# A change to a kernel

A Trainium2 kernel in Tile for eight cores. Each change is traced through the code before it is run; then its result is given, and at the end why.

## The inputs

From the reference program:

~~~python
D_MODEL = 1024
BATCH = 1
SEQ = 256
DEPTH = 2
HEAD_DIM = 64
A_HEADS = 8
B_HEADS = 4
C_HEADS = 4
A_WIDTH = A_HEADS * HEAD_DIM
B_WIDTH = B_HEADS * HEAD_DIM
C_WIDTH = C_HEADS * HEAD_DIM
MIX_WIDTH = A_WIDTH + B_WIDTH + C_WIDTH
MOBA_BLOCK = 256
MOBA_TOPK = 3
MOBA_QCHUNK = 128
RET_CHUNK = 256
MLSTM_CHUNK = 128
PAD_MULT = 256
CONV_K = 4
RMS_EPS = 1e-6
HEAD_NORM_EPS = 1e-5
ROPE_BASE = 10000.0
SPLIT_SIZES = [A_WIDTH] * 4 + [B_WIDTH] * 4 + [C_WIDTH] * 5 + [C_HEADS, C_HEADS]
N_IN = sum(SPLIT_SIZES)
kernel_name = "hymba_style_moba_retention_mlstm_trunk"
_drawn_inputs = setup_float32
def setup_float32(seed: int = 0) -> dict:
    key = jax.random.key(0)
    ks = jax.random.split(key, 12)
    f32 = jnp.float32
    x = jax.random.normal(ks[0], (BATCH, SEQ, D_MODEL), f32)
    norm_w = 1.0 + 0.02 * jax.random.normal(ks[1], (DEPTH, D_MODEL), f32)
    w_in = jax.random.normal(ks[2], (DEPTH, D_MODEL, N_IN), f32) * D_MODEL ** -0.5
    conv_w = jax.random.normal(ks[3], (DEPTH, CONV_K, 2 * C_WIDTH), f32) * CONV_K ** -0.5
    conv_b = 0.02 * jax.random.normal(ks[4], (DEPTH, 2 * C_WIDTH), f32)
    i_bias = 0.1 * jax.random.normal(ks[5], (DEPTH, C_HEADS), f32)
    f_bias = jnp.linspace(3.0, 6.0, C_HEADS, dtype=f32)[None, :] + 0.1 * jax.random.normal(ks[6], (DEPTH, C_HEADS), f32)
    gate_bias = jnp.concatenate([i_bias, f_bias], axis=-1)
    ret_norm_w = 1.0 + 0.02 * jax.random.normal(ks[7], (DEPTH, B_WIDTH), f32)
    mlstm_norm_w = 1.0 + 0.02 * jax.random.normal(ks[8], (DEPTH, C_WIDTH), f32)
    w_out = jax.random.normal(ks[9], (DEPTH, MIX_WIDTH, D_MODEL), f32) * MIX_WIDTH ** -0.5
    final_norm_w = 1.0 + 0.02 * jax.random.normal(ks[10], (D_MODEL,), f32)
    return {"x": x, "norm_w": norm_w, "w_in": w_in, "conv_w": conv_w, "conv_b": conv_b,
            "gate_bias": gate_bias, "ret_norm_w": ret_norm_w, "mlstm_norm_w": mlstm_norm_w,
            "w_out": w_out, "final_norm_w": final_norm_w}
def setup_float32(seed=0):
    import zlib
    import numpy as np
    out = dict(_drawn_inputs(seed))
    spreads = {}
    factors = {'conv_b': 5.166, 'ret_norm_w': 5.813, 'mlstm_norm_w': 7.318, 'final_norm_w': 2.912}
    for name, (base, spread) in spreads.items():
        noise = np.random.default_rng([zlib.crc32(name.encode()), seed]).standard_normal(out[name].shape)
        drawn = base * np.exp(spread * noise) if base else spread * noise
        out[name] = __import__('jax').numpy.asarray(drawn.astype(out[name].dtype))
    for name, factor in factors.items():
        out[name] = (out[name] * factor).astype(out[name].dtype)
    return out
def setup_inputs():
    return {k: jnp.asarray(v).astype(jnp.bfloat16) for k, v in setup_float32(0).items()}
~~~

## The kernel

This version passes the check below.

~~~python
import math
import numpy as np
import concourse.bass as bass
from concourse import mybir
BF = mybir.dt.bfloat16
F32 = mybir.dt.float32
ALU = mybir.AluOpType
ACTF = mybir.ActivationFunctionType
AX = mybir.AxisListType
GROUPS = [list(range(8))]
NEG = -1.0e30
def input_shard_spec():
    eight = ("core_a", "core_b", "hbm")
    return {"w_out": (None, None, eight), "final_norm_w": (eight,)}
def _tables():
    cb = np.zeros((8, 128, 512), np.float32)
    fl = np.zeros((8, 128, 12), np.float32)
    theta = 1.0 / (10000.0 ** np.linspace(0.0, 1.0, 32))
    ang = np.arange(256)[None, :] * theta[:, None]
    cos, sin = np.cos(ang), np.sin(ang)
    cos64 = np.concatenate([cos, cos], 0)
    sin64 = np.concatenate([sin, -sin], 0)
    for r in range(8):
        slope = 2.0 ** (-(r + 1))
        fl[r, 64, 8:12] = (-slope, 0.0, 0.0, 1.0)
        fl[r, 65, 8:12] = (0.0, 1.0, slope, 0.0)
        if r < 4:
            cb[r, :, 0:256] = np.concatenate([cos64, cos64], 0)
            cb[r, :, 256:512] = np.concatenate([sin64, sin64], 0)
            fl[r, :, 1] = 1.0
            fl[r, :, 3] = 20.0
            fl[r, :, 7] = math.log(2.0 ** (5.0 + r) - 1.0)
        else:
            fl[r, :, 0] = 1.0
            fl[r, :, 2] = 0.5
            fl[r, :, 5] = 2.0
    return cb, fl
def kernel(tc, ins, outs):
    import ml_dtypes
    nc = tc.nc
    x, w_in, w_out = ins["x"], ins["w_in"], ins["w_out"]
    out = outs[0]
    V, S, G, T = nc.vector, nc.scalar, nc.gpsimd, nc.tensor
    cb_np, fl_np = _tables()
    cb_d = nc.inline_tensor(cb_np.astype(ml_dtypes.bfloat16), name="cb_tab")
    fl_d = nc.inline_tensor(fl_np, name="fl_tab")
    ENG = mybir.EngineType
    with (
        tc.sbuf_pool(name="const", bufs=1) as cp,
        tc.sbuf_pool(name="work", bufs=2) as wp,
        tc.psum_pool(name="psum", bufs=1) as pp,
        tc.manual_schedule(engines={ENG.PE, ENG.DVE, ENG.Activation, ENG.SP}),
    ):
        def bank(i, dt=F32):
            return pp.tile([128, 512 if dt == F32 else 1024], dt, name=f"bank{i}", tag=f"bank{i}")
        xs = [cp.tile([128, 1024], BF, name=f"xs{b}") for b in range(2)]
        nrow = cp.tile([16, 128], BF, name="nrow")
        crow = cp.tile([16, 128], BF, name="crow")
        fl = cp.tile([128, 12], F32, name="fl")
        gb8 = cp.tile([128, 2, 8], BF, name="gb8")
        fw = cp.tile([128, 128], BF, name="fw")
        cb = cp.tile([128, 512], BF, name="cb")
        xown = cp.tile([128, 2, 128], BF, name="xown")
        Wt = [cp.tile([128, 8, 584], BF, name=f"w{l}") for l in range(2)]
        Wo = [cp.tile([128, 8, 128], BF, name=f"wo{l}") for l in range(2)]
        wv = [w_in[l].rearrange("(k p) n -> p k n", p=128) for l in range(2)]
        wgr = [cp.tile([128, 8, 8], BF, name=f"wgr{l}") for l in range(2)]
        crowf = cp.tile([16, 512], BF, name="crowf")
        onesf = cp.tile([128, 128], F32, name="onesf")
        V.memset(onesf[:], 1.0)
        zrow = cp.tile([128, 256], F32, name="zrow")
        V.memset(zrow[:], 0.0)
        onesb = cp.tile([128, 256], BF, name="onesb")
        V.memset(onesb[:], 1.0)
        hrow = cp.tile([4, 256], BF, name="hrow")
        V.memset(crow[:], 0.0)
        identf = cp.tile([128, 128], F32, name="identf")
        G.affine_select(out=identf[:], in_=onesf[:], pattern=[[1, 128]], compare_op=ALU.is_equal, fill=0.0, base=0, channel_multiplier=-1)
        tri = cp.tile([128, 128], BF, name="tri")
        G.affine_select(out=tri[:], in_=onesb[:, 0:128], pattern=[[1, 128]], compare_op=ALU.is_ge, fill=0.0, base=0, channel_multiplier=-1)
        ntri = cp.tile([128, 128], BF, name="ntri")
        G.tensor_scalar(out=ntri[:], in0=tri[:], scalar1=-1.0, scalar2=1.0, op0=ALU.mult, op1=ALU.mult)
        nones = cp.tile([128, 128], BF, name="nones")
        V.memset(nones[:], -1.0)
        cmask = cp.tile([128, 128], BF, name="cmask")
        G.affine_select(out=cmask[:], in_=zrow[:, 0:128], pattern=[[-1, 128]], compare_op=ALU.is_ge, fill=NEG, base=0, channel_multiplier=1)
        iot = cp.tile([128, 256], F32, name="iot")
        G.iota(iot[64:66, :], pattern=[[1, 256]], base=0, channel_multiplier=0, allow_small_or_imprecise_dtypes=True)
        qkx = [cp.tile([66, 256], BF, name=f"qkx{h}") for h in range(2)]
        maskE = cp.tile([128, 128], F32, name="maskE")
        G.affine_select(out=maskE[:], in_=zrow[:, 0:128], pattern=[[1, 128]], compare_op=ALU.is_ge, fill=1.0e30, base=0, channel_multiplier=-1)
        def piece(l, c0, off, n=64):
            nc.sync.dma_start(out=Wt[l][:, :, c0:c0 + n], in_=wv[l][:, :, off if isinstance(off, slice) else bass.ds(off, n)])
        def load_wo(l):
            for h in range(2):
                nc.sync.dma_start(out=Wo[l][64 * h:64 * h + 64], in_=w_out[l, 512 * h:512 * h + 512, :].rearrange("(r p) n -> p r n", p=64))
        nc.sync.dma_start(out=xs[0][:], in_=x[0, 0:128, :])
        spid = nc.sync.partition_id()
        S.dma_start(out=nrow[:], in_=ins["norm_w"].rearrange("l (k p) -> (l k) p", p=128))
        S.dma_start(out=xs[1][:], in_=x[0, 128:256, :])
        S.preload_act_table_set("natural_log_exp_and_others")
        st = spid // 4
        ubase = nc.sync.snap(spid * 64 + st * 768 + 2048)
        piece(0, 128, ubase)
        nc.sync.dma_start(out=fl[:], in_=fl_d[bass.ds(spid, 1)].rearrange("o p n -> p (o n)"))
        nc.sync.dma_start(out=gb8[:], in_=ins["gate_bias"][:, :].unsqueeze(0).to_broadcast([128, 2, 8]))
        with nc.allow_non_contiguous_dma(reason="gate columns"):
            nc.sync.dma_start(out=wgr[0][:], in_=wv[0][:, :, 4352:4360])
        piece(0, 192, ubase + 256)
        G.dma_start(out=crowf[0:8, :], in_=ins["conv_w"].rearrange("l j c -> (l j) c"))
        G.dma_start(out=crowf[8:10, :], in_=ins["conv_b"][:, :])
        ugate = nc.sync.snap(spid * 64 + st * 1024 + 2816)
        abase = nc.sync.snap(spid * 64)
        vpid = nc.vector.partition_id()
        vc = nc.vector.snap(vpid % 4)
        vc64 = nc.vector.snap((vpid % 4) * 64)
        vn1 = nc.vector.snap(vpid + 8)
        G.dma_start(out=hrow[0:2, :], in_=ins["ret_norm_w"][:, :])
        G.dma_start(out=hrow[2:4, :], in_=ins["mlstm_norm_w"][:, :])
        nc.sync.dma_start(out=cb[:], in_=cb_d[bass.ds(spid, 1)].rearrange("o p n -> p (o n)"))
        piece(0, 0, abase)
        piece(0, 64, abase + 512)
        piece(0, 448, ubase + 512)
        piece(0, 512, ubase + 768)
        piece(0, 384, abase + 1024)
        piece(0, 320, ugate)
        piece(0, 256, abase + 1536)
        load_wo(0)
        nc.sync.dma_start(out=xown[:], in_=x[0].rearrange("(b p) d -> p b d", p=128)[:, :, bass.ds(spid * 128, 128)])
        def warm(n, cols=256):
            wps = bank(7)
            for _ in range(n):
                T.matmul(wps[:, 0:cols], lhsT=onesb[:, 0:128], rhs=onesb[:, 0:cols], start=True, stop=True)
        eps6 = cp.tile([128, 1], F32, name="eps6")
        V.memset(eps6[:], 1e-6)
        eps5 = cp.tile([128, 1], F32, name="eps5")
        V.memset(eps5[:], 1e-5)
        yU = cp.tile([128, 2, 128], F32, name="yU")
        V.memset(yU[:], 0.0)
        pexp = cp.tile([128, 2], F32, name="pexp")
        V.memset(pexp[:], -0.5)
        pbs = [cp.tile([128, 260], BF, name=f"pb{l}") for l in range(2)]
        for l in range(2):
            V.memset(pbs[l][:, 0:4], 0.0)
        vt = [cp.tile([128, 2, 130], BF, name=f"v{l}") for l in range(2)]
        identb = cp.tile([128, 128], BF, name="identb")
        V.tensor_copy(identb[:], identf[:])
        ident = identb[:]
        permb = cp.tile([128, 128], BF, name="permb")
        pv = permb[:].rearrange("p (g h c) -> p g h c", g=2, h=2)
        iv = identf[:].rearrange("p (g h c) -> p g h c", g=2, h=2)
        V.tensor_copy(pv[:, :, 0, :], iv[:, :, 1, :])
        V.tensor_copy(pv[:, :, 1, :], iv[:, :, 0, :])
        perm = permb[:]
        warm(8)
        ncp = bank(6, BF)
        T.transpose(ncp[:, 0:16], nrow[:, :], ident[0:16, 0:16])
        ncol = cp.tile([128, 16], F32, name="ncol")
        V.tensor_copy(ncol[:], ncp[:, 0:16])
        hT0 = cp.tile([128, 8, 256], BF, name="hT0")
        ss0 = cp.tile([128, 2], F32, name="ss0")
        tps = [[(bank(2, BF), 0), (bank(3, BF), 4)], [(bank(4, BF), 0), (bank(5, BF), 4), (bank(1, BF), 6)]]
        for b in range(2):
            junk = wp.tile([128, 1024], BF, name="junk")
            S.activation(junk[:], xs[b][:], ACTF.Square, accum_out=ss0[:, b:b + 1])
        def tp(b, k, n=1):
            p, k0 = [g for g in tps[b] if g[1] <= k][-1]
            return p[:, (k - k0) * 128:(k - k0 + n) * 128]
        def tposes(b):
            for k in range(8):
                T.transpose(tp(b, k), xs[b][:, k * 128:(k + 1) * 128], ident)
        def evac(b, k0, k1):
            V.tensor_tensor(out=hT0[:, k0:k1, b * 128:(b + 1) * 128], in0=tp(b, k0, k1 - k0).rearrange("p (k t) -> p k t", t=128),
                            in1=ncol[:, k0:k1].unsqueeze(2).to_broadcast([128, k1 - k0, 128]), op=ALU.mult)
        def evac_act(b, k):
            S.activation(hT0[:, k, b * 128:(b + 1) * 128], tp(b, k), ACTF.Copy, scale=ncol[:, k:k + 1])
        def wgate(l):
            V.tensor_scalar(out=Wt[l][:, :, 576:578], in0=wgr[l][:].rearrange("p k (a c) -> p k a c", a=2)[:, :, :, bass.ds(vc, 1)].rearrange("p k a c -> p k (a c)"), scalar1=fl[:, 0:1], scalar2=None, op0=ALU.mult)
        def rs_from(dst, src, eps, scale):
            S.activation(dst, src, ACTF.Ln, bias=eps[:], scale=scale)
            S.activation(dst, dst, ACTF.Exp, scale=-0.5)
        gb = cp.tile([128, 2, 2], F32, name="gb")
        dg = cp.tile([128, 2, 5, 128], BF, name="dg")
        ccol = cp.tile([128, 10], F32, name="ccol")
        cols = cp.tile([128, 16], F32, name="cols")
        nw1 = cp.tile([128, 1], F32, name="nw1")
        hwu = cp.tile([128, 2], F32, name="hwu")
        hcol = cp.tile([128, 4], F32, name="hcol")
        hsel = cp.tile([4, 128], BF, name="hsel")
        V.memset(hsel[:, 0:64], 0.0)
        tposes(0)
        evac(0, 0, 4)
        tposes(1)
        evac(0, 4, 8)
        warm(6)
        rc0 = cp.tile([128, 2], F32, name="rc0")
        evac_act(1, 6)
        S.activation(rc0[:], ss0[:], ACTF.Ln, bias=eps6[:], scale=1.0 / 1024.0)
        evac_act(1, 7)
        S.activation(rc0[:], rc0[:], ACTF.Exp, scale=-0.5)
        evac(1, 0, 4)
        wgate(0)
        evac(1, 4, 6)
        RB0 = cp.tile([128, 256], F32, name="RB0")
        tab = cp.tile([128, 2, 256], BF, name="tab")
        def diags(l, js):
            for j in js:
                c = ccol[:, 8 + l:9 + l] if j == 4 else ccol[:, 4 * l + j:4 * l + j + 1]
                G.tensor_scalar(out=dg[:, l, j, :], in0=ident, scalar1=c, scalar2=1.0, op0=ALU.mult, op1=ALU.mult)
        def dgv(l, js):
            for j in js:
                c = ccol[:, 8 + l:9 + l] if j == 4 else ccol[:, 4 * l + j:4 * l + j + 1]
                V.tensor_scalar(out=dg[:, l, j, :], in0=ident, scalar1=c, scalar2=None, op0=ALU.mult)
        def mktab(l):
            V.tensor_scalar(out=tab[:, l, :], in0=cb[:, 0:256], scalar1=ccol[:, 4 * l + 3:4 * l + 4], scalar2=None, op0=ALU.add)
        def consts_b():
            h2 = wp.tile([128, 2], F32, name="h2")
            G.tensor_scalar(out=hwu[:], in0=hcol[:, 0:2], scalar1=fl[:, 1:2], scalar2=0.5, op0=ALU.mult, op1=ALU.mult)
            G.tensor_scalar(out=h2[:], in0=hcol[:, 2:4], scalar1=fl[:, 0:1], scalar2=0.5, op0=ALU.mult, op1=ALU.mult)
            G.tensor_tensor(out=hwu[:], in0=hwu[:], in1=h2[:], op=ALU.add)
        def make_layer(l, hT, RB, rc):
            w = Wt[l]
            t = {}
            B2 = [128, 2, 64]
            def sb(name, shape, dt=F32):
                t[name] = wp.tile(shape, dt, name=name)
                return t[name]
            def proj(dst, c0, ks=range(8)):
                for k in ks:
                    T.matmul(dst, lhsT=w[:, k, c0:c0 + 128], rhs=hT[:, k, :], start=(k == 0), stop=(k == 7))
            def gates(b):
                t[f"gp{b}"] = bank(3 if b else 0)
                for k in range(8):
                    T.matmul(t[f"gp{b}"][:, 0:2], lhsT=hT[:, k, b * 128:(b + 1) * 128], rhs=w[:, k, 576:578], start=(k == 0), stop=(k == 7))
            def if2(b):
                if b == 0:
                    sb("if2", [128, 2, 2])
                V.scalar_tensor_tensor(out=t["if2"][:, b, :], in0=t[f"gp{b}"][:, 0:2], scalar=rc[:, b:b + 1], in1=gb[:, l, :], op0=ALU.mult, op1=ALU.add)
            def af():
                i = t["if2"]
                af = sb("af", [128, 2])
                V.scalar_tensor_tensor(out=af[:], in0=i[:, :, 1], scalar=-1.0, in1=i[:, :, 1], op0=ALU.mult, op1=ALU.max)
                S.activation(af[:], af[:], ACTF.Exp, scale=-1.0)
                S.activation(af[:], af[:], ACTF.Ln, bias=1.0)
            def set0():
                S.preload_act_table_set("exp_and_others")
            def set6():
                S.preload_act_table_set("natural_log_exp_and_others")
            def ihl():
                h = sb("ih", [128, 2, 2], BF)
                V.tensor_copy(h[:, 0, :], t["if2"][:, :, 0])
                V.tensor_tensor(out=h[:, 1, :], in0=t["if2"][:, :, 0], in1=h[:, 0, :], op=ALU.subtract)
            def lf():
                h, f = sb("lh", [128, 2, 2], BF), sb("lf", [128, 2])
                V.scalar_tensor_tensor(out=h[:, 0, :], in0=t["if2"][:, :, 1], scalar=0.0, in1=t["af"][:], op0=ALU.min, op1=ALU.subtract)
                V.scalar_tensor_tensor(out=f[:], in0=t["if2"][:, :, 1], scalar=0.0, in1=t["af"][:], op0=ALU.min, op1=ALU.subtract)
            def lf2():
                V.tensor_tensor(out=t["lh"][:, 1, :], in0=t["lf"][:], in1=t["lh"][:, 0, :], op=ALU.subtract)
            def abi():
                t["ab"] = p = bank(4)
                for b in range(2):
                    for j in range(2):
                        T.matmul(p[:, b * 128:(b + 1) * 128], lhsT=t["ih"][:, j, b:b + 1].to_broadcast([128, 128]), rhs=ident, start=(j == 0 and b == 0), stop=False)
            def abf():
                p, h = t["ab"], t["lh"]
                for j in range(2):
                    last = j == 1
                    T.matmul(p[:, 0:128], lhsT=h[:, j, 0:1].to_broadcast([128, 128]), rhs=ntri[:], start=False, stop=False)
                    T.matmul(p[:, 128:256], lhsT=h[:, j, 0:1].to_broadcast([128, 128]), rhs=nones[:], start=False, stop=False)
                    T.matmul(p[:, 128:256], lhsT=h[:, j, 1:2].to_broadcast([128, 128]), rhs=ntri[:], start=False, stop=last)
            def fp():
                t["fp"] = p = bank(0)
                h = t["lh"]
                for j in range(2):
                    T.matmul(p[:, 0:2], lhsT=tri[:], rhs=h[:, j, :], start=(j == 0), stop=False)
                for j in range(2):
                    T.matmul(p[:, 1:2], lhsT=onesb[:, 0:128], rhs=h[:, j, 0:1], start=False, stop=(j == 1))
            def ac():
                V.tensor_tensor(out=sb("ac", [128, 2])[:], in0=t["if2"][:, :, 0], in1=t["fp"][:, 0:2], op=ALU.subtract)
            def fc():
                V.tensor_scalar(out=sb("fc", [128, 2])[:], in0=t["fp"][:, 0:2], scalar1=-1.0, scalar2=math.log(2.0), op0=ALU.mult, op1=ALU.add)
            def scan():
                V.tensor_tensor_scan(out=sb("mx", [128, 384])[:, 0:256], data0=t["ab"][:, 0:256], data1=zrow[:], initial=0.0, op0=ALU.max, op1=ALU.max)
            def mrow():
                h = sb("mh", [1, 2, 256], BF)
                S.copy(h[:, 0, :], t["mx"][0:1, 0:256])
                G.tensor_tensor(out=h[:, 1, :], in0=t["mx"][0:1, 0:256], in1=h[:, 0, :], op=ALU.subtract)
            def mp():
                t["mp"] = p = bank(7)
                for b in range(2):
                    for j in range(2):
                        T.matmul(p[:, b:b + 1], lhsT=t["mh"][:, j, b * 128:(b + 1) * 128], rhs=onesb[0:1, 0:1], start=(b == 0 and j == 0), stop=(b == 1 and j == 1))
            def masks():
                mx = t["mx"]
                V.tensor_tensor(out=mx[:, 256:384], in0=mx[:, 128:256], in1=maskE[:], op=ALU.add)
                G.tensor_tensor(out=mx[:, 0:128], in0=mx[:, 0:128], in1=maskE[:], op=ALU.add)
            def exps():
                et = sb("et", [128, 384])
                S.activation(et[:, 256:384], t["mx"][:, 256:384], ACTF.Exp, bias=t["ac"][:, 1:2], scale=-1.0)
                S.activation(et[:, 0:256], t["mx"][:, 0:256], ACTF.Exp, bias=t["ac"][:, 0:1], scale=-1.0)
            def flo():
                f = sb("flo", [128, 2])
                for b in range(2):
                    S.activation(f[:, b:b + 1], t["mp"][:, b:b + 1], ACTF.Exp, scale=-1.0, bias=t["fc"][:, b:b + 1])
            def pu(ks):
                if 0 in ks:
                    t["pu"] = bank(1)
                proj(t["pu"][:, 0:256], 128, ks)
            def pb():
                V.tensor_tensor(out=pbs[l][:, 4:260], in0=t["pu"][:, 0:256], in1=RB[:], op=ALU.mult)
            def upre():
                t["up"] = p = bank(3)
                T.matmul(p[:, 0:256], lhsT=dg[:, l, 4, :], rhs=onesb[:, 0:256], start=True, stop=False)
            def conv3():
                p = t["up"]
                for j in range(3 if l else 4):
                    T.matmul(p[:, 0:256], lhsT=dg[:, l, j, :], rhs=pbs[l][:, 1 + j:257 + j], start=False, stop=False)
            def conv():
                p = t["up"]
                T.matmul(p[:, 0:256], lhsT=ident, rhs=t["pc"][:], start=False, stop=False)
                T.matmul(p[:, 0:256], lhsT=perm, rhs=t["psn"][:], start=False, stop=True)
            def eu():
                S.activation(sb("eu", [128, 256])[:], t["up"][:, 0:256], ACTF.Tanh, bias=fl[:, 3:4], scale=fl[:, 2:3])
            def quku():
                V.scalar_tensor_tensor(out=sb("qu", [64, 256], BF)[:], in0=t["eu"][0:64], scalar=1.0, in1=t["up"][0:64, 0:256], op0=ALU.add, op1=ALU.mult)
                V.scalar_tensor_tensor(out=sb("ku", [64, 256], BF)[:], in0=t["eu"][64:128], scalar=1.0, in1=t["up"][64:128, 0:256], op0=ALU.add, op1=ALU.mult)
            def su():
                t["su"] = p = bank(0)
                T.matmul(p[:, 0:256], lhsT=t["ku"][:, 0:128], rhs=t["qu"][:], start=True, stop=True)
                T.matmul(p[:, 256:384], lhsT=t["ku"][:, 128:256], rhs=t["qu"][:, 128:256], start=True, stop=True)
            def pa(ks):
                if 0 in ks:
                    t["pa"] = bank(5)
                proj(t["pa"][:, 0:256], 0, ks)
            def qa():
                t["qa"] = qkx[0]
                V.scalar_tensor_tensor(out=t["qa"][0:64, :], in0=t["pa"][0:64, 0:256], scalar=0.125, in1=RB[0:64, :], op0=ALU.mult, op1=ALU.mult)
            def ka():
                t["ka"] = qkx[1]
                V.tensor_tensor(out=t["ka"][0:64, :], in0=t["pa"][64:128, 0:256], in1=RB[64:128, :], op=ALU.mult)
            def sam():
                t["sa"] = p = bank(1)
                T.matmul(p[:, 0:128], lhsT=ident, rhs=cmask[:], start=True, stop=False)
                T.matmul(p[:, 256:384], lhsT=ident, rhs=cmask[:], start=False, stop=False)
            def sa():
                p, q, k = t["sa"], t["qa"], t["ka"]
                T.matmul(p[:, 0:128], lhsT=q[:, 0:128], rhs=k[:, 0:128], start=False, stop=False)
                for i in range(2):
                    T.matmul(p[:, 128 + 128 * i:256 + 128 * i], lhsT=q[:, 128:256], rhs=k[:, 128 * i:128 * i + 128], start=False, stop=(i == 1))
            def nm():
                n = sb("nm", [128, 2])
                V.tensor_reduce(out=n[:, 0:1], in_=t["sa"][:, 0:128], axis=AX.X, op=ALU.max, negate=True)
                V.tensor_reduce(out=n[:, 1:2], in_=t["sa"][:, 128:384], axis=AX.X, op=ALU.max, negate=True)
            def pm():
                p, s = sb("pm", [128, 384], BF), sb("sm", [128, 2])
                S.activation(p[:, 0:128], t["sa"][:, 0:128], ACTF.Exp, bias=t["nm"][:, 0:1], accum_out=s[:, 0:1])
                S.activation(p[:, 128:384], t["sa"][:, 128:384], ACTF.Exp, bias=t["nm"][:, 1:2], accum_out=s[:, 1:2])
            def ptp():
                t["ptp"] = p = bank(5, BF)
                for i in range(3):
                    T.transpose(p[:, i * 128:(i + 1) * 128], t["pm"][:, i * 128:(i + 1) * 128], ident)
            def pt():
                S.copy(sb("pt", [128, 384], BF)[:], t["ptp"][:, 0:384])
            def tok(b, ks=range(8)):
                if 0 in ks:
                    t[f"tk{b}"] = bank(6 if b else 2)
                for k in ks:
                    T.matmul(t[f"tk{b}"][:, 0:192], lhsT=hT[:, k, b * 128:(b + 1) * 128], rhs=w[:, k, 384:576], start=(k == 0), stop=(k == 7))
            def tok0a():
                tok(0, range(5))
            def tok0b():
                tok(0, range(5, 8))
            def pc():
                V.tensor_tensor(out=sb("pc", [128, 256], BF)[:], in0=pbs[l][:, 4:260], in1=tab[:, l, :] if l else cb[:, 0:256], op=ALU.mult)
            def psn():
                (G if l else V).tensor_tensor(out=sb("psn", [128, 256], BF)[:], in0=pbs[l][:, 4:260], in1=cb[:, 256:512], op=ALU.mult)
            def vv(b):
                S.activation(vt[l][:, b, 0:128], t[f"tk{b}"][:, 0:128], ACTF.Copy, scale=rc[:, b:b + 1])
            def vvv(b):
                V.tensor_scalar(out=vt[l][:, b, 0:128], in0=t[f"tk{b}"][:, 0:128], scalar1=rc[:, b:b + 1], scalar2=None, op0=ALU.mult)
            def arc():
                G.tensor_scalar(out=sb("arc", [128, 2])[:], in0=rc[:], scalar1=fl[:, 2:3], scalar2=1.0, op0=ALU.mult, op1=ALU.mult)
                G.tensor_scalar(out=sb("hrc", [128, 2])[:], in0=rc[:], scalar1=0.5, scalar2=1.0, op0=ALU.mult, op1=ALU.mult)
            def eo(b):
                if b == 0:
                    sb("eo", [128, 2, 64])
                S.activation(t["eo"][:, b, :], t[f"tk{b}"][:, 128:192], ACTF.Tanh, bias=fl[:, 3:4], scale=t["arc"][:, b:b + 1])
            def wm():
                V.scalar_tensor_tensor(out=sb("wm", [128, 384], BF)[:], in0=t["su"][:, 0:384], scalar=0.03125, in1=t["et"][:], op0=ALU.mult, op1=ALU.mult)
            def ou():
                t["ou"] = p = bank(4)
                m, v = t["wm"], vt[l]
                T.matmul(p[:, 0:65], lhsT=m[:, 0:128], rhs=v[:, 0, 64:129], start=True, stop=True)
                T.matmul(p[:, 66:131], lhsT=m[:, 128:256], rhs=v[:, 0, 64:129], start=True, stop=False)
                T.matmul(p[:, 66:131], lhsT=m[:, 256:384], rhs=v[:, 1, 64:129], start=False, stop=True)
            def hh1():
                ouv = t["ou"][:, 0:132].rearrange("p (b c) -> p b c", b=2)
                dd, d1 = sb("dd", [128, 2]), sb("d1", [128, 2])
                V.tensor_tensor(out=d1[:], in0=ouv[:, :, 64], in1=t["flo"][:], op=ALU.max)
                h = sb("hh", B2)
                V.scalar_tensor_tensor(out=h[:], in0=t["eo"][:], scalar=1.0, in1=ouv[:, :, 0:64], op0=ALU.add, op1=ALU.mult)
                V.scalar_tensor_tensor(out=dd[:], in0=ouv[:, :, 64], scalar=-1.0, in1=d1[:], op0=ALU.mult, op1=ALU.max)
                G.tensor_tensor(out=dd[:], in0=dd[:], in1=dd[:], op=ALU.mult)
            def hh2a():
                h = t["hh"]
                bs, mv, q4 = sb("bs", [128, 2, 6]), sb("mv", [128, 2, 2]), sb("q4", [128, 2])
                for b in range(2):
                    V.bn_stats(out=bs[:, b, :], in_=h[:, b, :])
                for b in range(2):
                    V.bn_aggr(out=mv[:, b, :], in_=bs[:, b, :])
            def hh2b():
                mv, q4 = t["mv"], t["q4"]
                V.scalar_tensor_tensor(out=q4[:], in0=t["dd"][:], scalar=1e-5, in1=mv[:, :, 1], op0=ALU.mult, op1=ALU.add)
                nmr = sb("nmr", [128, 2])
                V.scalar_tensor_tensor(out=nmr[:], in0=mv[:, :, 0], scalar=-1.0, in1=rc[:], op0=ALU.mult, op1=ALU.mult)
                rq = sb("rq", [128, 2])
                G.tensor_tensor(out=rq[:], in0=q4[:], in1=pexp[:], op=ALU.pow)
            def rqa():
                V.reciprocal(t["sm"][:], t["sm"][:])
                V.tensor_tensor(out=sb("rqa", [128, 2])[:], in0=rc[:], in1=t["sm"][:], op=ALU.mult)
            def oa():
                t["oa"] = p = bank(0)
                q, v = t["pt"], vt[l]
                T.matmul(p[:, 0:64], lhsT=q[:, 0:128], rhs=v[:, 0, 0:64], start=True, stop=True)
                T.matmul(p[:, 64:128], lhsT=q[:, 128:256], rhs=v[:, 0, 0:64], start=True, stop=False)
                T.matmul(p[:, 64:128], lhsT=q[:, 256:384], rhs=v[:, 1, 0:64], start=False, stop=True)
            def gg(b):
                t[f"gg{b}"] = p = bank(3 if b else 2)
                for k in range(8):
                    T.matmul(p[:, 0:128], lhsT=hT[:, k, b * 128:(b + 1) * 128], rhs=w[:, k, 256:384], start=(k == 0), stop=(k == 7))
            def eg(b):
                if b == 0:
                    sb("eg", [128, 2, 128])
                S.activation(t["eg"][:, b, :], t[f"gg{b}"][:, 0:128], ACTF.Tanh, scale=t["hrc"][:, b:b + 1])
            def sg(b):
                if b == 0:
                    sb("sg", [128, 2, 128])
                V.scalar_tensor_tensor(out=t["sg"][:, b, :], in0=t["eg"][:, b, :], scalar=1.0, in1=t[f"gg{b}"][:, 0:128], op0=ALU.add, op1=ALU.mult)
            def ya():
                y = sb("yA", B2, BF)
                for b in range(2):
                    V.scalar_tensor_tensor(out=y[:, b, :], in0=t["oa"][:, 64 * b:64 * b + 64], scalar=t["rqa"][:, b:b + 1], in1=t["sg"][:, b, 0:64], op0=ALU.mult, op1=ALU.mult)
            def hm():
                h = sb("hm", B2)
                for b in range(2):
                    S.activation(h[:, b, :], t["hh"][:, b, :], ACTF.Identity, bias=t["nmr"][:, b:b + 1], scale=rc[:, b:b + 1])
            def yu():
                for b in range(2):
                    V.scalar_tensor_tensor(out=yU[:, b, 64:128], in0=t["hm"][:, b, :], scalar=t["rq"][:, b:b + 1], in1=t["sg"][:, b, 64:128], op0=ALU.mult, op1=ALU.mult)
            def yma():
                yp = [bank(1, BF), bank(4, BF)]
                for b in range(2):
                    T.transpose(yp[b][0:64, 0:128], t["yA"][:, b, :], ident)
                    S.activation(yma_[l][b][:], yp[b][0:64, 0:128], ACTF.Copy, scale=0.5)
            def ymu():
                yp = [bank(5), bank(6)]
                for b in range(2):
                    T.transpose(yp[b][:, 0:128], yU[:, b, :], identf[:])
                S.activation(ymu_[l][0][64:128, :], yp[0][64:128, 0:128], ACTF.Copy, scale=hwu[64:128, l:l + 1])
                V.tensor_scalar(out=ymu_[l][1][64:128, :], in0=yp[1][64:128, 0:128], scalar1=hwu[64:128, l:l + 1], scalar2=None, op0=ALU.mult)
            env = dict(locals())
            env["warm"] = warm
            return lambda names: [env[n.split(":")[0]](*([eval(n.split(":")[1])] if ":" in n else [])) for n in names.split()] and t
        yma_ = [[cp.tile([64, 128], BF, name=f"yma{l}{b}") for b in range(2)] for l in range(2)]
        ymu_ = [[cp.tile([128, 128], BF, name=f"ymu{l}{b}") for b in range(2)] for l in range(2)]
        yas = [cp.tile([128, 8, 256], BF, name=f"yas{l}") for l in range(2)]
        def split_gather(l):
            def run():
                y = yas[l]
                dst = [y[0:64, :, 0:128], y[0:64, :, 128:256], y[64:128, :, 0:128], y[64:128, :, 128:256]]
                src = [yma_[l][0][:], yma_[l][1][:], ymu_[l][0][64:128, :], ymu_[l][1][64:128, :]]
                with tc.collective(replica_groups=GROUPS, shared_outs=dst, sems=4) as cc:
                    incs = [cc.remote_dma_broadcast_einops(dst[i], src[i], remote_sem=cc.sems[i], repeat="R p f -> S p R f") for i in range(4)]
                    for i in range(4):
                        cc.wait_inc(cc.sems[i], incs[i], acquire=[dst[i]])
                return y
            return run
        def gather(dst, src):
            with tc.collective(replica_groups=GROUPS, shared_outs=[dst], sems=1) as cc:
                (recv,) = cc.sems
                inc = cc.remote_dma_broadcast_einops(dst, src, remote_sem=recv, repeat="R p f -> S p R f")
                cc.wait_inc(recv, inc, acquire=[dst])
        def w2_piece(i, held=False):
            if i == 0:
                with nc.allow_non_contiguous_dma(reason="gate columns"):
                    nc.sync.dma_start(out=wgr[1][:], in_=wv[1][:, :, 4352:4360])
                return
            v1 = [(128, ubase), (192, ubase + 256), (448, ubase + 512), (512, ubase + 768), (384, abase + 1024), (0, abase), (64, abase + 512), (320, ugate), (256, abase + 1536)][i - 1]
            if held is not False:
                V.tensor_copy(Wt[1][64:128, 0, v1[0]:v1[0] + 2], held)
            piece(1, *v1)
        for i in range(6):
            w2_piece(i)
        def rc_split(rc, l):
            h = cp.tile([128, 2, 2], BF, name=f"rch{l}")
            def hi():
                V.tensor_copy(h[:, 0, :], rc[:])
            def lo():
                V.tensor_tensor(out=h[:, 1, :], in0=rc[:], in1=h[:, 0, :], op=ALU.subtract)
            return h, hi, lo
        def rb_mm(h):
            rb = bank(6)
            for b in range(2):
                for j in range(2):
                    T.matmul(rb[:, b * 128:(b + 1) * 128], lhsT=h[:, j, b:b + 1].to_broadcast([128, 128]), rhs=ident, start=(j == 0), stop=(j == 1))
            return rb
        rch0, rhi0, rlo0 = rc_split(rc0, 0)
        L = make_layer(0, hT0, RB0, rc0)
        def mkgb(l):
            V.scalar_tensor_tensor(out=gb[:, l, :], in0=gb8[:, l, :].rearrange("p (a c) -> p a c", a=2)[:, :, bass.ds(vc, 1)].rearrange("p a c -> p (a c)"), scalar=fl[:, 0:1], in1=fl[:, 6:8], op0=ALU.mult, op1=ALU.add)
        L("gates:0 gates:1")
        mkgb(0)
        rhi0()
        L("if2:0")
        rlo0()
        L("pu:range(8) if2:1 af")
        rb = rb_mm(rch0)
        V.tensor_copy(crow[0:10, 0:64], crowf[0:10, bass.ds(vc64, 64)])
        V.tensor_copy(crow[0:10, 64:128], crowf[0:10, 256:512][:, bass.ds(vc64, 64)])
        S.copy(RB0[:], rb[:, 0:256])
        L("ihl")
        ccp = bank(2, BF)
        T.transpose(ccp[:, 0:16], crow[:, :], ident[0:16, 0:16])
        L("abi warm:3 lf set0")
        V.tensor_scalar(out=ccol[:], in0=ccp[:, 0:10], scalar1=fl[:, 0:1], scalar2=None, op0=ALU.mult)
        diags(0, (4, 0))
        for h in range(2):
            G.tensor_scalar(out=qkx[h][64:66, :], in0=iot[64:66, :], scalar1=fl[64:66, 8 + 2 * h:9 + 2 * h], scalar2=fl[64:66, 9 + 2 * h:10 + 2 * h], op0=ALU.mult, op1=ALU.add)
        for l in range(2):
            for b in range(2):
                G.tensor_copy(vt[l][:, b, 128:129], fl[:, 5:6])
        L("lf2")
        V.tensor_copy(hsel[:, 64:128], hrow[:, bass.ds(vc64, 64)])
        L("pb arc abf fp")
        dgv(0, (1, 2, 3))
        L("pc psn scan upre conv3 conv")
        hcp = bank(2, BF)
        T.transpose(hcp[:, 16:20], hsel[:, :], ident[0:4, 0:4])
        L("pa:range(8) ac fc")
        V.tensor_copy(hcol[:], hcp[:, 16:20])
        L("masks")
        consts_b()
        L("eu exps mrow quku qa ka tok0a su tok0b sam sa mp tok:1 wm")
        L("nm vv:0 eo:0 flo vvv:1")
        mkgb(1)
        V.tensor_copy(nw1[:], ncol[:, bass.ds(vn1, 1)])
        L("pm eo:1 gg:0 ou ptp gg:1 hh1 hh2a rqa hh2b eg:0 pt eg:1 hm sg:0 oa sg:1 ya warm:5")
        ga = split_gather(0)
        L("yma yu ymu set6 warm:9")
        for i in (6, 7):
            w2_piece(i, ymu_[0][1][64:128, 0:2])
        mktab(1)
        wgate(1)
        dgv(1, (4, 0, 1, 2))
        ya0 = ga()
        x1p = [bank(0), bank(2)]
        for b in range(2):
            T.matmul(x1p[b][:, 0:128], lhsT=xown[:, b, :], rhs=ident, start=True, stop=False)
        for b in range(2):
            for r in range(8):
                T.matmul(x1p[b][:, 0:128], lhsT=Wo[0][:, r, :], rhs=ya0[:, r, b * 128:(b + 1) * 128], start=False, stop=(r == 7))
        x1n = [cp.tile([128, 128], BF, name=f"x1n{b}") for b in range(2)]
        x1m = cp.tile([128, 256], BF, name="x1m")
        sq = cp.tile([128, 256], BF, name="sq")
        for b in range(2):
            if b:
                V.tensor_scalar(out=x1n[b][:], in0=x1p[b][:, 0:128], scalar1=nw1[:], scalar2=None, op0=ALU.mult)
            else:
                S.activation(x1n[b][:], x1p[b][:, 0:128], ACTF.Copy, scale=nw1[:])
            S.activation(sq[:, b * 128:(b + 1) * 128], x1p[b][:, 0:128], ACTF.Square)
        warm(4)
        sp_ = bank(6)
        for b in range(2):
            T.matmul(sp_[:, b:b + 1], lhsT=sq[:, b * 128:(b + 1) * 128], rhs=onesb[:, 0:1], start=True, stop=True)
        warm(3)
        ssm = cp.tile([128, 2], F32, name="ssm")
        V.tensor_copy(ssm[:], sp_[:, 0:2])
        for b in range(2):
            V.tensor_copy(x1m[:, b * 128:(b + 1) * 128], x1p[b][:, 0:128])
        hT1 = cp.tile([128, 8, 256], BF, name="hT1")
        ssa = cp.tile([128, 8, 2], F32, name="ssa")
        with tc.collective(replica_groups=GROUPS, shared_outs=[hT1[:], ssa[:]], sems=3) as cc:
            incs = []
            for b in range(2):
                incs.append(cc.remote_dma_broadcast_einops(hT1[:, :, b * 128:(b + 1) * 128], x1n[b][:], remote_sem=cc.sems[b], repeat="R p f -> S p R f"))
            inc2 = cc.remote_dma_broadcast_einops(ssa[:], ssm[:], remote_sem=cc.sems[2], repeat="R p f -> S p R f")
            cc.wait_inc(cc.sems[0], incs[0], acquire=[hT1[:, :, 0:128]])
            cc.wait_inc(cc.sems[1], incs[1], acquire=[hT1[:, :, 128:256]])
            cc.wait_inc(cc.sems[2], inc2, acquire=[ssa[:]])
        ss1 = cp.tile([128, 2], F32, name="ss1")
        L = None
        V.tensor_reduce(out=ss1[:], in_=ssa[:].rearrange("p r b -> p b r"), axis=AX.X, op=ALU.add)
        rc1 = cp.tile([128, 2], F32, name="rc1")
        rs_from(rc1[:], ss1[:], eps6, 1.0 / 1024.0)
        RB1 = cp.tile([128, 256], F32, name="RB1")
        rch1, rhi1, rlo1 = rc_split(rc1, 1)
        L = make_layer(1, hT1, RB1, rc1)
        L("gates:0 tok:0 gates:1 pu:range(5)")
        L("if2:0")
        rhi1()
        L("if2:1")
        rlo1()
        L("af")
        rb = rb_mm(rch1)
        L("pu:range(5,8) ihl")
        for i in (8, 9):
            w2_piece(i, hT1[64:128, 0, 128:130])
        V.tensor_copy(Wo[1][0:64, 0, 0:2], hT1[0:64, 0, 128:130])
        load_wo(1)
        nc.sync.dma_start(out=fw[:], in_=ins["final_norm_w"][:].unsqueeze(0).to_broadcast([128, 128]))
        S.copy(RB1[:], rb[:, 0:256])
        L("set0 lf lf2 pb abi abf fp arc vv:0 eo:0 pa:range(8) psn scan pc ac fc masks mrow qa ka upre conv3 conv eu exps tok:1 sam sa mp quku flo su gg:0 vv:1 eo:1 nm wm warm:2 ou gg:1 pm eg:0 ptp eg:1 hh1 hh2a rqa hh2b warm:5 pt hm oa sg:0 sg:1 ya warm:4")
        ga = split_gather(1)
        L("yma yu ymu set6 warm:5")
        ya1 = ga()
        op = [bank(0), bank(2)]
        om = [cp.tile([128, 128], BF, name=f"om{b}") for b in range(2)]
        oss = [cp.tile([128, 1], F32, name=f"oss{b}") for b in range(2)]
        oma = [cp.tile([128, 8, 128], BF, name=f"oma{b}") for b in range(2)]
        osa = [cp.tile([128, 8, 1], F32, name=f"osa{b}") for b in range(2)]
        for b in range(2):
            T.matmul(op[b][:, 0:128], lhsT=x1m[:, b * 128:(b + 1) * 128], rhs=ident, start=True, stop=False)
        for b in range(2):
            for r in range(8):
                T.matmul(op[b][:, 0:128], lhsT=ya1[:, r, b * 128:(b + 1) * 128], rhs=Wo[1][:, r, :], start=False, stop=(r == 7))
        junk3 = wp.tile([128, 128], F32, name="junk3")
        for b in range(2):
            S.activation(junk3[:], op[b][:, 0:128], ACTF.Square, accum_out=oss[b][:])
            V.tensor_tensor(out=om[b][:], in0=op[b][:, 0:128], in1=fw[:], op=ALU.mult)
        with tc.collective(replica_groups=GROUPS, shared_outs=[oma[0][:], oma[1][:], osa[0][:], osa[1][:]], sems=4) as cc:
            dsts = (osa[0], oma[0], osa[1], oma[1])
            incs = [cc.remote_dma_broadcast_einops(d[:], m[:], remote_sem=cc.sems[i], repeat="R p f -> S p R f") for i, (d, m) in enumerate(zip(dsts, (oss[0], om[0], oss[1], om[1])))]
            for i, d in enumerate(dsts):
                cc.wait_inc(cc.sems[i], incs[i], acquire=[d[:]])
        st_ = cp.tile([128, 2], F32, name="st")
        fin = cp.tile([128, 2, 1024], BF, name="fin")
        def rstd(b):
            V.tensor_reduce(out=st_[:, b:b + 1], in_=osa[b][:].rearrange("p r o -> p o r"), axis=AX.X, op=ALU.add)
            rs_from(st_[:, b:b + 1], st_[:, b:b + 1], eps6, 1.0 / 1024.0)
        def emit(b, c0, c1, e):
            V.tensor_scalar(out=fin[:, b, 128 * c0:128 * c1], in0=oma[b][:, c0:c1].rearrange("p r d -> p (r d)"), scalar1=st_[:, b:b + 1], scalar2=None, op0=ALU.mult)
            e.dma_start(out=out[0, b * 128:(b + 1) * 128, 128 * c0:128 * c1], in_=fin[:, b, 128 * c0:128 * c1])
        rstd(0)
        rstd(1)
        emit(0, 0, 2, nc.sync)
        emit(0, 2, 8, S)
        emit(1, 0, 4, nc.sync)
        emit(1, 4, 8, S)
~~~

## The check

Each version is built for the chip and then run in the instruction-level simulator with its race detector on. The run must end, and the outputs must be finite and agree with the reference within bounds. A version can fail by a data race, a semaphore race, a deadlock, NaN or inf, wrong values, a read of memory that it has not written, or a refusal by the build. The simulator fills memory that was never written with NaN and refuses most reads of bytes that still belong to an earlier tile. Tile gives a tile its slot at its first write; tiles of one tag take their slots in the order in which the code first writes them, while other ready work may be reordered; a deadlock over slots is found when the kernel is built.

## Change 1, to the kernel above

~~~diff
--- before.py
+++ after.py
@@ -159,7 +159,7 @@
         V.tensor_copy(ncol[:], ncp[:, 0:16])
         hT0 = cp.tile([128, 8, 256], BF, name="hT0")
         ss0 = cp.tile([128, 2], F32, name="ss0")
-        tps = [[(bank(2, BF), 0), (bank(3, BF), 4)], [(bank(4, BF), 0), (bank(5, BF), 4), (bank(1, BF), 6)]]
+        tps = [[(bank(0, BF), 0), (bank(2, BF), 2), (bank(3, BF), 5)], [(bank(4, BF), 0), (bank(5, BF), 3), (bank(1, BF), 6)]]
         for b in range(2):
             junk = wp.tile([128, 1024], BF, name="junk")
             S.activation(junk[:], xs[b][:], ACTF.Square, accum_out=ss0[:, b:b + 1])
@@ -188,19 +188,23 @@
         hcol = cp.tile([128, 4], F32, name="hcol")
         hsel = cp.tile([4, 128], BF, name="hsel")
         V.memset(hsel[:, 0:64], 0.0)
+        def mkgb(l):
+            V.scalar_tensor_tensor(out=gb[:, l, :], in0=gb8[:, l, :].rearrange("p (a c) -> p a c", a=2)[:, :, bass.ds(vc, 1)].rearrange("p a c -> p (a c)"), scalar=fl[:, 0:1], in1=fl[:, 6:8], op0=ALU.mult, op1=ALU.add)
         tposes(0)
-        evac(0, 0, 4)
+        evac(0, 0, 2)
+        evac(0, 2, 5)
         tposes(1)
-        evac(0, 4, 8)
+        evac(0, 5, 8)
         warm(6)
         rc0 = cp.tile([128, 2], F32, name="rc0")
         evac_act(1, 6)
         S.activation(rc0[:], ss0[:], ACTF.Ln, bias=eps6[:], scale=1.0 / 1024.0)
         evac_act(1, 7)
         S.activation(rc0[:], rc0[:], ACTF.Exp, scale=-0.5)
-        evac(1, 0, 4)
+        evac(1, 0, 3)
         wgate(0)
-        evac(1, 4, 6)
+        mkgb(0)
+        evac(1, 3, 6)
         RB0 = cp.tile([128, 256], F32, name="RB0")
         tab = cp.tile([128, 2, 256], BF, name="tab")
         def diags(l, js):
@@ -367,9 +371,9 @@
                 for k in ks:
                     T.matmul(t[f"tk{b}"][:, 0:192], lhsT=hT[:, k, b * 128:(b + 1) * 128], rhs=w[:, k, 384:576], start=(k == 0), stop=(k == 7))
             def tok0a():
-                tok(0, range(5))
+                tok(0, range(3))
             def tok0b():
-                tok(0, range(5, 8))
+                tok(0, range(3, 8))
             def pc():
                 V.tensor_tensor(out=sb("pc", [128, 256], BF)[:], in0=pbs[l][:, 4:260], in1=tab[:, l, :] if l else cb[:, 0:256], op=ALU.mult)
             def psn():
@@ -506,41 +510,37 @@
             return rb
         rch0, rhi0, rlo0 = rc_split(rc0, 0)
         L = make_layer(0, hT0, RB0, rc0)
-        def mkgb(l):
-            V.scalar_tensor_tensor(out=gb[:, l, :], in0=gb8[:, l, :].rearrange("p (a c) -> p a c", a=2)[:, :, bass.ds(vc, 1)].rearrange("p a c -> p (a c)"), scalar=fl[:, 0:1], in1=fl[:, 6:8], op0=ALU.mult, op1=ALU.add)
-        L("gates:0 gates:1")
-        mkgb(0)
+        L("gates:0 gates:1 pu:range(3)")
         rhi0()
+        V.tensor_copy(crow[0:10, 0:64], crowf[0:10, bass.ds(vc64, 64)])
         L("if2:0")
         rlo0()
-        L("pu:range(8) if2:1 af")
-        rb = rb_mm(rch0)
-        V.tensor_copy(crow[0:10, 0:64], crowf[0:10, bass.ds(vc64, 64)])
         V.tensor_copy(crow[0:10, 64:128], crowf[0:10, 256:512][:, bass.ds(vc64, 64)])
-        S.copy(RB0[:], rb[:, 0:256])
-        L("ihl")
+        L("if2:1 af")
         ccp = bank(2, BF)
         T.transpose(ccp[:, 0:16], crow[:, :], ident[0:16, 0:16])
-        L("abi warm:3 lf set0")
+        rb = rb_mm(rch0)
+        S.copy(RB0[:], rb[:, 0:256])
+        L("pu:range(3,8) set0")
         V.tensor_scalar(out=ccol[:], in0=ccp[:, 0:10], scalar1=fl[:, 0:1], scalar2=None, op0=ALU.mult)
         diags(0, (4, 0))
+        L("ihl abi upre")
+        dgv(0, (1, 2, 3))
+        L("lf")
         for h in range(2):
             G.tensor_scalar(out=qkx[h][64:66, :], in0=iot[64:66, :], scalar1=fl[64:66, 8 + 2 * h:9 + 2 * h], scalar2=fl[64:66, 9 + 2 * h:10 + 2 * h], op0=ALU.mult, op1=ALU.add)
         for l in range(2):
             for b in range(2):
                 G.tensor_copy(vt[l][:, b, 128:129], fl[:, 5:6])
-        L("lf2")
         V.tensor_copy(hsel[:, 64:128], hrow[:, bass.ds(vc64, 64)])
-        L("pb arc abf fp")
-        dgv(0, (1, 2, 3))
-        L("pc psn scan upre conv3 conv")
+        L("lf2 pb arc abf fp pc psn scan conv3 conv")
         hcp = bank(2, BF)
         T.transpose(hcp[:, 16:20], hsel[:, :], ident[0:4, 0:4])
         L("pa:range(8) ac fc")
         V.tensor_copy(hcol[:], hcp[:, 16:20])
         L("masks")
         consts_b()
-        L("eu exps mrow quku qa ka tok0a su tok0b sam sa mp tok:1 wm")
+        L("eu exps mrow quku qa ka su tok0a sam sa tok0b mp tok:1 wm")
         L("nm vv:0 eo:0 flo vvv:1")
         mkgb(1)
         V.tensor_copy(nw1[:], ncol[:, bass.ds(vn1, 1)])
~~~

### Trace

1. The diff, hunk by hunk.
- `tps`: block 0 now sits in banks 0, 2, 3 with first chunks 0, 2, 5; block 1 in banks 4, 5, 1 with first chunks 0, 3, 6.
- `mkgb` is defined earlier, the `evac` ranges are recut, and `mkgb(0)` is issued between `wgate(0)` and `evac(1, 3, 6)`.
- `tok0a`/`tok0b` split at 3 instead of 5 (bank 2).
- Layer 0 start: `pu` is split 3/5 (bank 1); the `crow` copies, `ccp` (bank 2), `rb_mm` (bank 6), `ihl`, `abi` (bank 4), `upre` (bank 3), `dgv`, `lf` and `lf2` move; `warm:3` goes.
- `su` (bank 0) now precedes `tok0a`, and `sam sa` (bank 1) fall between the two token halves.

2. Does `tp` choose the right columns? It takes the last group with `g[1] <= k`. Block 0: k=0,1 go to bank 0 at columns 0 and 128; k=2,3,4 to bank 2 at 0, 128, 256; k=5,6,7 to bank 3 at 0, 128, 256. Block 1: k=0..2 to bank 4, 3..5 to bank 5, 6 and 7 to bank 1 at 0 and 128. Each bank tile holds 1024 bf16, so the largest end, 384, fits.

3. Does each evacuation stay inside one group? `evac(0,0,2)` reads bank 0 columns 0:256; `evac(0,2,5)` reads bank 2 0:384; `evac(0,5,8)` bank 3 0:384. `evac(1,0,3)` and `evac(1,3,6)` read banks 4 and 5, 0:384. `evac_act(1,6)` and `evac_act(1,7)` read bank 1 and are unchanged. Chunks 0..7 of `hT0` are written once for each block: 2+3+3 and 3+3+2. The scale slice `ncol[:, k0:k1]` follows the range. Transposes write bf16 pairs in aligned runs of 128, which the Trainium skill's PSUM page allows to land at their own addresses.

4. Who holds bank 0 after its new first tile? The tps tile is written by `tposes(0)` and read by `evac(0,0,2)`. The next bank-0 tile is `gp0` in `gates:0`, later in the code. Then `fp`, `su`, `oa`. First writes follow code order, and `evac(0,0,2)` stands before `gates:0` without depending on it. No slot cycle.

5. `mkgb(0)` early: are its bytes written? It reads `gb8` (SP DMA issued early), `fl` (SP DMA), register `vc` (DVE snap, earlier), and writes `gb`, created before `tposes(0)`. `wgate(0)` just before it already needs `fl` and `wgr[0]`. `if2:0` reads `gb` later. `mkgb(1)` still finds the name, now in the same function scope higher up. Nothing is read before its write.

6. `L("gates:0 gates:1 pu:range(3)")`. The string splits on spaces; `eval("range(3)")` gives k=0,1,2. `0 in ks` takes bank 1 and k=0 has `start=True`. Later `pu:range(3,8)` finds `t["pu"]` and goes 3..7, with stop at 7. What touches bank 1 in between? On PE, between the halves come `ccp` (bank 2) and `rb_mm` (bank 6). Starts there clear bits in their own banks only, since the zero region is one bank by the Trainium skill's PSUM page. The partial sum in bank 1 survives. The prior tps tile in bank 1 was read by both `evac_act` calls, ahead of it.

7. `crow` and `ccp`. Both copies on DVE write `crow[0:10, 0:64]` and `[0:10, 64:128]` before `T.transpose(ccp[:, 0:16], crow[:, :], ...)`; rows 10..15 come from the memset. `ccp` in bank 2 follows the tps tile there, read by `evac(0,2,5)`. Its reader, the `ccol` copy on DVE, comes before `hcp` is created in bank 2.

8. `rb_mm(rch0)` needs both halves of `rch0`: `rhi0()` and `rlo0()` now stand before it, and `rc0` is ready from the ACT Exp. Bank 6 was `ncp`, copied to `ncol` long before. `RB0` is written by ACT before `pb`.

9. Is the activation set right? ACT order: `af` with Exp and Ln, then the `RB0` copy, then `set0`. The Ln is done before the switch, and layer 0 next uses Tanh and Exp. No Ln follows until `set6`.

10. `ihl abi upre`: `ihl` reads `if2[:, :, 0]`, written for both b. `abi` opens bank 4, with `start` only at b=0, j=0; b=1 columns then have clear bits and are overwritten, and j=1 adds. The tps tile in bank 4 was read by `evac(1,0,3)`. `abf` adds later. Does anything else start in bank 4 meanwhile? `upre` is bank 3, `fp` bank 0. The group holds.

11. `upre` moved ahead of `pb`: its operands are `dg[:, 0, 4, :]` and `onesb`. `diags(0, (4, 0))` on GpSimd is coded just before, from `ccol`. Bank 3 before it: `gp1`, read by `if2:1`, which is coded earlier, so `up` can take the slot. `start=True` clears bank 3, and then `conv3` and `conv` add with no other writer in bank 3 until `gg:1`. `dgv(0, (1,2,3))` writes other slices of `dg` and precedes `conv3`; slice 0 comes from `diags`.

12. Could engines wait in a ring? PE order: gates, pu 0-2, `ccp`, `rb`, pu 3-7, `abi`, `upre`, `abf`, `fp`. DVE order: `rhi0`, crow, `if2:0`, `rlo0`, crow, `if2:1`, `af` part, `ccol`, `ihl`, `dgv`, `lf`, `hsel`, `lf2`, `pb`. `ccp` waits on the crow copies, `ccol` on `ccp`, `abi` on `ihl`, `upre` on GpSimd `diags` after `ccol`, `lf` on the ACT Ln. Every edge points backwards in code order. GpSimd is scheduled, but its work waits only on earlier code and writes no PSUM.

13. Does `lf` still precede its users? `lf` writes `lh[:, 0]` and `lf`, `lf2` writes `lh[:, 1]`, then `abf fp`. `scan` follows `abf`, `pc psn` follow `pb`. The dropped `warm:3` result had no reader.

14. The tail: `su` writes bank 0 after `fp` was read by `ac` and `fc`. `tok0a` does k=0..2 in bank 2 after `hcol` read `hcp`; `sam sa` write bank 1, whose `pu` tile was read by `pb`; `tok0b` does k=3..7 with stop at 7. The start of `sam` clears bank 1, not bank 2, so the open token group keeps its bits. `qa`/`ka` stand before `sa`, `quku` before `su`. `vv:0` comes after `tok0b`. Layer 1 calls `tok:0` whole and never the split halves.

15. Weighing: no fault found. The riskiest new access is `upre`, starting bank 3 early and leaving it open; `if2:1` before it and the absence of any other bank-3 writer until `gg:1` close that. The sums involved are the same as before. The forecast is a pass.

Verdict before the run: it passes the check (chance of passing: 95 in 100).

### Result

The version passed the check.

## Why change 1 passed

A near version read memory that it had not written, or went out of bounds:

~~~text
concourse.bass_interp.WorkerFailure: Worker process crashed during simulation: 1 (exit code 1), 2 (exit code 1), 3 (exit code 1), 4 (exit code 1), 5 (exit code 1), 6 (exit code 1), 7 (exit code 1), 8 (exit code 1)
Worker 1 raised RuntimeError: Attempt to read data for sbuf tensor dg_222 (id: 51) accessed memory that's uninitialized
(The other workers' errors are in this exception's `raised`, and on stderr.)
~~~

From that version to this one:

~~~diff
--- before.py
+++ after.py
@@ -524,8 +524,8 @@
         L("pu:range(3,8) set0")
         V.tensor_scalar(out=ccol[:], in0=ccp[:, 0:10], scalar1=fl[:, 0:1], scalar2=None, op0=ALU.mult)
+        diags(0, (4, 0))
         L("ihl abi upre")
         dgv(0, (1, 2, 3))
         L("lf")
-        diags(0, (4, 0))
         for h in range(2):
             G.tensor_scalar(out=qkx[h][64:66, :], in0=iot[64:66, :], scalar1=fl[64:66, 8 + 2 * h:9 + 2 * h], scalar2=fl[64:66, 9 + 2 * h:10 + 2 * h], op0=ALU.mult, op1=ALU.add)
~~~

The fragile spot is `upre`, moved ahead of `pb`. Its matmul reads `dg[:, l, 4, :]` as stationary operand, and for layer 0 only `diags(0, (4, 0))` on GpSimd writes that slice. Here `diags(0, (4, 0))` stands before `L("ihl abi upre")`, so the write precedes the read in the code. Tile takes dependencies from the order in which accesses are traced, so the matmul waits for the GpSimd write.

The near version had `diags(0, (4, 0))` after `L("lf")`, hence after `upre`. No earlier line writes `dg[:, 0, 4, :]`, and a later write gives the matmul nothing to wait for. The simulator stopped with a read of uninitialized memory in `dg_222`. The message names the tensor but no instruction; the reader is the `upre` matmul by elimination, since `conv3`, the only other reader of layer 0's slices of `dg`, stands after both `diags` and `dgv` in either version.

The deciding rule comes from the code's order and the message. In the earlier kernel `upre` came just before `conv3`, long after `diags(0, (4, 0))`.

Bank 3 also holds: `if2:1` reads `gp1` before `up` takes the slot, and no other matmul starts a group there until `gg:1`. On a chip, the near version's order would let `upre` read whatever bytes lay in `dg`; not run.

The trace in hindsight. The forecast was right. Step 11 decided it: it named `dg[:, 0, 4, :]` as the operand of the moved `upre` and closed it with `diags(0, (4, 0))` "coded just before", the very line whose displacement broke the near version. Step 15 names `upre` as the riskiest access but closes it there by bank 3 alone, leaving the operand to step 11. The run settles the order doubts of step 12 for the simulator. Recounted: the column ends of 384 in steps 2 and 3, the 2+3+3 and 3+3+2 chunks, and the halves 0..2 and 3..7 agree with the code.

To carry over. When a matmul is moved earlier to fill a gap, find the line that writes each slice it reads and check that this line still stands earlier in the code, above all where another engine builds the operand.
